# A change to a kernel

A Trainium2 kernel in Tile for eight cores. Each change is traced through the code before it is run; then its result is given, and at the end why.

## The inputs

From the reference program:

~~~python
D_MODEL = 1024
BATCH = 1
SEQ = 512
DEPTH = 2
HEAD_DIM = 64
SB_HEADS = 8
SB_WIDTH = SB_HEADS * HEAD_DIM
CONV_CH = 512
CONV_WIDTH = 3
ATT_HEADS = 16
KV_HEADS = 4
GQA_REP = ATT_HEADS // KV_HEADS
ATT_WIDTH = ATT_HEADS * HEAD_DIM
KV_WIDTH = KV_HEADS * HEAD_DIM
IDX_HEADS = 8
IDX_DIM = 64
TOPK_MAX = 256
REL_BUCKETS = 32
REL_MAX_DIST = 128
FFN_HIDDEN = ((-(-8 * D_MODEL // 3) + 255) // 256) * 256
QBLOCK = 128
EPS = 1e-6
N_EVEN = (DEPTH + 1) // 2
N_ODD = DEPTH // 2
EVEN_IN = 3 * SB_WIDTH + 3 * CONV_CH
ODD_IN = ATT_WIDTH + 2 * KV_WIDTH + IDX_HEADS * IDX_DIM + IDX_DIM + IDX_HEADS
kernel_name = "hybrid_stickbreak_shortconv_dsa_block"
_drawn_inputs = setup_float32
def setup_float32(seed: int = 0) -> dict:
    key = jax.random.key(0)
    ks = jax.random.split(key, 14)
    f32 = jnp.float32
    nrm = lambda k, shape, fan_in: jax.random.normal(k, shape, f32) * fan_in ** -0.5
    return {
        'x': jax.random.normal(ks[0], (BATCH, SEQ, D_MODEL), f32),
        'norm_mix': 1.0 + 0.01 * jax.random.normal(ks[1], (DEPTH, D_MODEL), f32),
        'norm_ffn': 1.0 + 0.01 * jax.random.normal(ks[2], (DEPTH, D_MODEL), f32),
        'ev_w_in': nrm(ks[3], (N_EVEN, D_MODEL, EVEN_IN), D_MODEL),
        'ev_conv_w': nrm(ks[4], (N_EVEN, CONV_WIDTH, CONV_CH), CONV_WIDTH),
        'ev_w_out': nrm(ks[5], (N_EVEN, SB_WIDTH + CONV_CH, D_MODEL), SB_WIDTH + CONV_CH),
        'od_w_in': nrm(ks[6], (N_ODD, D_MODEL, ODD_IN), D_MODEL),
        'od_q_gain': 1.0 + 0.01 * jax.random.normal(ks[7], (N_ODD, HEAD_DIM), f32),
        'od_k_gain': 1.0 + 0.01 * jax.random.normal(ks[8], (N_ODD, HEAD_DIM), f32),
        'od_w_out': nrm(ks[9], (N_ODD, ATT_WIDTH, D_MODEL), ATT_WIDTH),
        'rel_bias': 0.5 * jax.random.normal(ks[10], (REL_BUCKETS, ATT_HEADS), f32),
        'ffn_w_gate': nrm(ks[11], (DEPTH, D_MODEL, FFN_HIDDEN), D_MODEL),
        'ffn_w_up': nrm(ks[12], (DEPTH, D_MODEL, FFN_HIDDEN), D_MODEL),
        'ffn_w_down': nrm(ks[13], (DEPTH, FFN_HIDDEN, D_MODEL), FFN_HIDDEN),
    }
def setup_float32(seed=0):
    import zlib
    import numpy as np
    out = dict(_drawn_inputs(seed))
    spreads = {}
    factors = {'norm_mix': 3.191,
     'norm_ffn': 12.887,
     'od_q_gain': 48.44,
     'od_k_gain': 54.881,
     'rel_bias': 8.0}
    for name, (base, spread) in spreads.items():
        noise = np.random.default_rng([zlib.crc32(name.encode()), seed]).standard_normal(out[name].shape)
        drawn = base * np.exp(spread * noise) if base else spread * noise
        out[name] = __import__('jax').numpy.asarray(drawn.astype(out[name].dtype))
    for name, factor in factors.items():
        out[name] = (out[name] * factor).astype(out[name].dtype)
    return out
def setup_inputs():
    return {k: jnp.asarray(v).astype(jnp.bfloat16) for k, v in setup_float32(0).items()}
~~~

## The kernel

This version passes the check below. Parts that the changes do not touch are left out, as marked.

~~~python
import math
import numpy as np
import ml_dtypes
from contextlib import ExitStack
import concourse.bass as bass
from concourse import mybir
AF = mybir.ActivationFunctionType
ALU = mybir.AluOpType
AX = mybir.AxisListType
BF = mybir.dt.bfloat16
F16 = mybir.dt.float16
F32 = mybir.dt.float32
G = [list(range(8))]
CORE = ("core_a", "core_b", "hbm")
NEG = -1.0e30
EPS = 1e-6
ROUNDS = 7
HEADS = [(gp * 8 + r, gp * 8 + 4 + r) for gp in range(2) for r in range(4)]
# ... lines 19 to 26 left out
def _bucket_of(dist):
    d = np.maximum(dist, 1).astype(np.float32)
    large = 16 + (np.log(d / np.float32(16)) / np.float32(math.log(8.0)) * np.float32(16)).astype(np.int32)
    large = np.minimum(large, 31)
    return np.where(dist < 16, dist, large)
def _consts():
    i = np.arange(128)
    same = (i[:, None] % 64) == (i[None, :] % 64)
    block = ((i[:, None] // 64) == (i[None, :] // 64))
    ones = np.ones((128, 128))
    anti = ((i[:, None] // 16) == (i[None, :] // 16)) * ((i[:, None] % 16) + (i[None, :] % 16) == 15)
    pairT = np.zeros((128, 128))
    pairT[:64] = same[:64]
    tri = -8.0 * (i[:, None] >= i[None, :])
    cmask = np.where(i[:, None] < i[None, :], 0.0, NEG)
    pairn = same * np.where(i[None, :] < 64, 1.0, -1.0)
    sel = np.zeros((128, 4, 8, 16))
# ... lines 44 to 50 stand in the diff
    same = ((i[:, None] % 64) == (i[None, :] % 64)).astype(float)
    lo = -same * (i[:, None] >= 64)
    half = (i // 64)[:, None]
    off = np.zeros((128, ROUNDS + 1, 2))
    st = np.zeros((128, ROUNDS))
    for r in range(ROUNDS):
# ... lines 57 to 60 left out
    return np.concatenate([same, lo, off[:, 0] - 0.005, dif.reshape(128, -1), st], 1).astype(np.float32)
def kernel(tc, ins, outs):
# ... lines 63 to 65 left out
    ident_d = nc.inline_tensor(np.eye(128).astype(ml_dtypes.bfloat16), name="ident_c")
    cst_d = nc.inline_tensor(_consts(), name="cst")
    cstf_d = nc.inline_tensor(_constsf(), name="cstf")
    q_i = np.arange(512)
    causal_d = nc.inline_tensor(np.where(q_i[None, :] <= q_i[:, None], 0.0, NEG).astype(ml_dtypes.bfloat16), name="causal")
    onehot = np.zeros((32, 512), np.float32)
# ... lines 72 to 74 left out
    with es:
        W = es.enter_context(tc.sbuf_pool(name="w", bufs=1))
        A = es.enter_context(tc.sbuf_pool(name="a", bufs=1))
# ... lines 78 to 80 left out
        def ps(tag, shape=None, dt=F32):
            return P.tile(shape or [128, 512], dt, name="ps_" + tag, tag=tag)
        def sb(name, shape, dt=BF, tag=None):
            return A.tile(shape, dt, name=name, tag=tag or name)
        def fit(name, tag, cap, shape, dt=BF):
            t = A.tile([128, cap], dt, name=name, tag=tag)
            n = math.prod(shape[1:])
            ap = t[0:shape[0], 0:n]
            if len(shape) == 3:
                ap = ap.rearrange("p (a b) -> p a b", a=shape[1])
            elif len(shape) == 4:
                ap = ap.rearrange("p (a b c) -> p a b c", a=shape[1], b=shape[2])
            return ap
        pin = tc.keep_in_program_order
        def pin_pool():
            sends = [i for i in nc.cur_bb.bb.instructions if "RemoteDMA" in type(i).__name__]
            if len(sends) > 1:
                tc.add_manual_dep(sends[-1], sends[-2].name,
                                  mybir.DependencyInfo(mybir.DependencyClass.NoSync, mybir.DependencyReason.DATA), reason="send order")
# ... lines 100 to 104 left out
        xn = [fit(f"xn{i}", f"og{i}", 1024, [128, 1024]) for i in range(4)]
        ident_t = W.tile([128, 128], BF, name="ident")
        nc.gpsimd.dma_start(out=ident_t[:], in_=ident_d[:, :])
        ident = ident_t[:]
        gsrc = W.tile([32, 128], BF, name="gsrc")
        nc.scalar.dma_start(out=gsrc[0:16, :], in_=ins["norm_mix"].rearrange("l (k p) -> (l k) p", p=128))
        nc.scalar.dma_start(out=gsrc[16:32, :], in_=ins["norm_ffn"].rearrange("l (k p) -> (l k) p", p=128))
        for t in range(4):
            nc.sync.dma_start(out=xn[t][:], in_=x[0, t * 128:(t + 1) * 128, :])
        w0 = W.tile([128, 4096], BF, name="w0", tag="bias")[:, 0:3072].rearrange("p (k s c) -> p k s c", k=8, s=6)
        win = ins["ev_w_in"]
        for slot, sec in ((0, 0), (1, 3), (2, 1), (3, 4), (4, 2), (5, 5)):
# ... lines 117 to 131 stand in the diff
                nc.sync.dma_start(out=wo0[hf * 64:(hf + 1) * 64, 2 * q4:2 * q4 + 2, :],
                                  in_=ins["ev_w_out"][0, hf * 512 + q4 * 128:hf * 512 + (q4 + 1) * 128, :].rearrange("(c p) n -> p c n", p=64))
        wg = W.tile([128, 8, 384], BF, name="wg")
        wu = W.tile([128, 8, 384], BF, name="wu")
        wd = W.tile([128, 3, 1024], BF, name="wd")
        nc.gpsimd.memset(wg[:, :, 352:384], 0.0)
        nc.gpsimd.memset(wu[:, :, 352:384], 0.0)
        nc.gpsimd.memset(wd[96:128, 2, :], 0.0)
        def load_up(l, ks=range(4)):
            for k in ks:
                for t_, nm in ((wg, "ffn_w_gate"), (wu, "ffn_w_up")):
                    nc.sync.dma_start(out=t_[:, 2 * k:2 * k + 2, 0:352], in_=ins[nm][l, k * 256:(k + 1) * 256, :].rearrange("(k p) c -> p k c", p=128))
# ... lines 144 to 148 left out
        cstf = W.tile([128, 258 + 3 * ROUNDS], F32, name="cstf")
        cm = W.tile([64, 512], BF, name="cm")
        qkg = W.tile([128, 2], BF, name="qkg")
        rb = W.tile([32, 16], BF, name="rb")
        oh = W.tile([32, 512], BF, name="oh")
# ... lines 154 to 156 left out
        w1v = ins["od_w_in"][0].rearrange("(k p) c -> p k c", p=128)
        w1 = W.tile([128, 8, 2120], BF, name="w1")
        wid = W.tile([128, 8, 2, 64], BF, name="wid")
        gate_d = D.tile([8, 64], BF, name="gate_d")
        def after(n, ap):
            g = nc.sync.dma_start(out=gate_d[n:n + 1, 0:ap.shape[1]], in_=ap)
            return tc.issue_after(g.ins)
        epsb = W.tile([128, 1], F32, name="epsb")
        nc.vector.memset(epsb[:], EPS)
        warm = W.tile([128, 512], BF, name="warm")
        nc.vector.memset(warm[:], 0.0)
        def warmup(n, lhsT=None, rhs=None, tag="t1"):
            pw_ = ps(tag)
            for _ in range(n):
                nc.tensor.matmul(pw_[:] if lhsT is None else pw_[0:lhsT.shape[1], :], lhsT if lhsT is not None else warm[:, 0:128], rhs if rhs is not None else warm[:], start=True, stop=True)
        mm = lambda *a, **k: pin(nc.tensor.matmul(*a, **k))
# ... lines 173 to 177 left out
        ptb = [[ps("z%d" % (2 * h + k), [128, 4, 256], BF) for k in range(2)] for h in range(2)]
        xTh = [A.tile([128, 8, 256], BF, name=f"xT{h}", tag=("xT", "xTb")[h]) for h in range(2)]
        pw0 = ps("t1")
        def square(t, eng):
            junk = sb("junk%d" % (t % 2), [128, 1024], BF, tag=("hl", "hr")[t % 2])
            if eng == 0:
                act(junk[:], xn[t][:], AF.Square, accum_out=ss[:, t:t + 1])
            else:
                pin(dve.scalar_tensor_tensor(out=junk[:], in0=xn[t][:], scalar=1.0, in1=xn[t][:],
                                             op0=ALU.mult, op1=ALU.mult, accum_out=ss[:, t:t + 1]))
        def fill0(n):
            for _ in range(n):
                mm(pw0[:], warm[:, 0:128], warm[:], start=True, stop=True)
        def turn_x(t):
            h, o = divmod(t, 2)
            for kt in range(8):
                pin(nc.tensor.transpose(ptb[h][kt // 4][:, kt % 4, o * 128:(o + 1) * 128], xn[t][:, kt * 128:(kt + 1) * 128], ident))
        def copy_x(h, kt, eng):
            src, g = ptb[h][kt // 4][:, kt % 4, :], gT[:, kt:kt + 1]
            if eng == 0:
# ... lines 198 to 204 stand in the diff
        gT = W.tile([128, 32], F32, name="gT")
        turn_x(1)
# ... lines 207 to 219 stand in the diff
        rhi = A.tile([128, 4], BF, name="rhi")
        rlo = A.tile([128, 4], BF, name="rlo")
        pin(dve.tensor_copy(rhi[:], rs[:]))
        pin(dve.tensor_tensor(out=rlo[:], in0=rs[:], in1=rhi[:], op=ALU.subtract))
        def proj(pp, slots, h):
            for kt in range(8):
                mm(pp, w0[:, kt, slots, :], xTh[h][:, kt, :], start=kt == 0, stop=kt == 7)
        pA, pC = ps("b0"), ps("t0")
        pBs = [ps("b1", [128, 256]), ps("z3", [128, 256])]
        for h in range(2):
# ... lines 230 to 239 stand in the diff
        act(R[:], pR[:], AF.Copy)
        pin(nc.scalar.preload_act_table(AF.Softplus))
        AT = A.tile([128, 512], BF, name="AT")
        BT = A.tile([128, 512], BF, name="BT")
        pin(dve.tensor_tensor(out=AT[:], in0=pA[:], in1=R[:], op=ALU.mult))
        for h in range(2):
            c_ = slice(256 * h, 256 * h + 256)
            pin(dve.tensor_tensor(out=BT[:, c_], in0=pBs[h][:], in1=R[:, c_], op=ALU.mult))
        zt, spt = [], []
        for b in range(4):
            n = 512 - 128 * b
            z = ps("z%d" % b, [128, n])
            mm(z[:], BT[0:64, b * 128:(b + 1) * 128], AT[0:64, b * 128:512], start=True, stop=False, skip_group_check=True)
            mm(z[:, 0:128], ident, cmask, start=False, stop=True, skip_group_check=True)
            s_ = sb("sp%d" % b, [128, n], F16)
            act(s_[:], z[:], AF.Softplus, scale=0.125)
            zt.append(z)
            spt.append(s_)
        pin(nc.scalar.preload_act_table_set(LNEXP))
        proj(pC[:, 256:512], slice(4, 6), 1)
        h_ = slice(64, 128)
        cwf = A.tile([128, 3], F32, name="cwf")
        pin(dve.tensor_copy(cwf[h_], cw[h_]))
        CV = A.tile([128, 512], BF, name="CV", tag="catR")
        pin(dve.tensor_tensor(out=CV[:], in0=pC[:], in1=R[:], op=ALU.mult))
        pO = ps("b0", [64, 512])
        mm(pO[:], warm[:, 0:64], warm[:], start=True, stop=False, skip_group_check=True)
# ... lines 267 to 274 left out
                pV = ps("t1", [128, 4, 64], BF)
# ... lines 276 to 285 left out
        cat = A.tile([128, 512], BF, name="cat")
        gg = A.tile([128, 512], BF, name="gg")
        yy = fit("yy", "fsum0", 512, [128, 512], F32)
        pin(dve.tensor_tensor(out=gg[h_], in0=BT[h_], in1=CV[h_], op=ALU.mult))
        pin(dve.tensor_scalar_mul(yy[h_], gg[h_], cwf[h_, 2:3]))
        pin(dve.scalar_tensor_tensor(out=yy[h_, 1:512], in0=gg[h_, 0:511], scalar=cwf[h_, 1:2], in1=yy[h_, 1:512], op0=ALU.mult, op1=ALU.add))
        pin(dve.scalar_tensor_tensor(out=yy[h_, 2:512], in0=gg[h_, 0:510], scalar=cwf[h_, 0:1], in1=yy[h_, 2:512], op0=ALU.mult, op1=ALU.add))
        own = lambda ap: ap.rearrange("p (c s f) -> p c s f", c=4, s=8)
        cat4 = cat[:].rearrange("p (s c f) -> p c s f", s=8, c=4)
        pin(dve.tensor_tensor(out=cat4[h_], in0=own(AT[h_]), in1=own(yy[h_]), op=ALU.mult))
        act(cat4[0:64], own(pO[:]), AF.Copy)
        pxo = ps("t0", [128, 8, 64], BF)
        for kt in range(8):
            pin(nc.tensor.transpose(pxo[:, kt, :], xo[:, kt * 128:(kt + 1) * 128], ident[0:64, 0:64]))
        xoT = A.tile([128, 8, 64], BF, name="xoT")
        pin(dve.tensor_copy(xoT[:], pxo[:]))
        ebf = W.tile([16, 1024], BF, name="ebf")
        eps_ = ps("t1", [16, 512])
        mm(eps_[:], rb[:], oh[:], start=True, stop=True)
        nc.gpsimd.memset(ebf[:, 512:1024], NEG)
        ed = D.tile([16, 1024], BF, name="ed")
        pin(dve.tensor_copy(ebf[:, 0:512], eps_[:]))
        catR = A.tile([128, 8, 64], BF, name="catR")
        coll(catR[:], cat[:].rearrange("p (s f) -> p s f", s=8), rearrange="R p S f -> S p R f")
        with after(0, catR[0:1, 0, 0:16]):
# ... lines 311 to 315 left out
            for c in range(4):
                nc.sync.dma_start(out=cm[16 * c:16 * c + 16, :], in_=causal_d[bass.ds(pid * 16 + 128 * c, 16), :])
        warmup(3, lhsT=cat[:, 0:128], tag="t0")
        def count(rows):
            return len(range(64)[rows])
        class Norm:
            def __init__(self, gcol, name):
                self.gcol, self.name = gcol, name
# ... lines 324 to 334 stand in the diff
                for kt in range(*kts):
                    self.last = nc.tensor.matmul(self.pn[:, rows], ones, self.sq[:, kt, rows], start=kt == 0, stop=kt == 7, skip_group_check=True)
                    pin(self.last)
            def rstd(self):
                l_ = sb("nl", [128, 64], F32)
                self.r = sb("nr", [128, 64], F32)
                nc.scalar.activation(l_[:], self.pn[:], AF.Ln, bias=epsb[:], scale=1.0 / 1024)
                nc.scalar.activation(self.r[:], l_[:], AF.Exp, scale=-0.5)
            def apply(self, h, kts=(0, 8), rows=slice(0, 64)):
                (a, b) = kts
                nc.vector.tensor_tensor(out=h, in0=self.xg[:, a:b, rows],
                                        in1=self.r[:, rows].unsqueeze(1).to_broadcast([128, b - a, count(rows)]), op=ALU.mult)
        def out_proj(w_, a_, tags, xres, xout, nm):
            for hf, cs in enumerate(((0, 5), (5, 8))):
                po = ps(tags[hf], [128, cs[1] - cs[0], 64])
# ... lines 350 to 357 stand in the diff
        def ffn(RC, l, nm, more, back, steps, sems, outs_):
            NR = len(RC)
            nm.rstd()
            with tc.issue_after(nm.last.ins):
                warmup(5, tag="t0")
            tc.keep_in_program_order(nc.scalar.preload_act_table(AF.Silu))
            hs, halls = [], []
            for i, rows in enumerate(RC):
                h = fit(f"hs{l}_{i}", f"hs{i}", 160, [128, 8, count(rows)])
                nm.apply(h[:], rows=rows)
                hs.append(h)
                halls.append(fit(f"hall{l}_{i}", f"hall{i}", 1280, [128, 8, 8 * count(rows)]))
            if l == 0:
                with after(6, hs[-1][0:1, 0, 0:12]):
                    load_down(0)
            with tc.collective(replica_groups=G, shared_outs=[t[:] for t in halls] + outs_, sems=NR + sems) as cc:
# ... lines 374 to 376 left out
                warmup(3, lhsT=hs[0][:].rearrange("p k f -> p (k f)")[:, 0:64], tag="t0")
                more(cc, halls)
                hds = {}
                def front(i):
                    n = count(RC[i])
                    pg = ps(("b0", "z0")[i % 2], [128, 3, 8 * n])
                    pu = ps(("b1", "z1")[i % 2], [128, 3, 8 * n])
                    for m in range(3):
                        for pp, w_ in ((pg, wg), (pu, wu)):
                            for kt in range(8):
# ... lines 387 to 399 left out
        def down(part, hd, n, tags, act_only=False):
# ... lines 401 to 403 left out
            while ct < 8:
                c1 = min(ct + per, 8)
                pd = ps(tags[k % len(tags)], [128, c1 - ct, 8 * n])
# ... lines 407 to 409 left out
                dst, src = part(ct, c1, pd)
                if k % 2 == 0 or act_only:
                    pin(nc.scalar.activation(dst, src, AF.Copy))
# ... lines 413 to 416 left out
        RC0 = (slice(0, 12), slice(12, 32), slice(32, 52), slice(52, 64))
        NR = len(RC0)
        recs = [fit(f"rec0_{i}", f"rec{i}", 1280, [128, 8, 8 * count(r)]) for i, r in enumerate(RC0)]
# ... lines 420 to 422 left out
        bias = W.tile([128, 4096], BF, name="bias", tag="bias")[:].rearrange("p (k c) -> p k c", k=8)
        def back0(cc, i, hd):
            n = count(RC0[i])
            if i == 0:
                with after(1, hd[0:1, 0, 0:12]):
                    for k in range(4):
                        nc.sync.dma_start(out=w1[:, 2 * k:2 * k + 2, 1536:2120], in_=w1v[:, 2 * k:2 * k + 2, 1536:2120])
                    for d2 in range(2):
                        nc.sync.dma_start(out=wid[:, :, d2, :], in_=w1v[:, :, 2048:2112])
                    nc.sync.dma_start(out=ed[:], in_=ebf[:])
# ... lines 433 to 453 stand in the diff
            if not nm1:
                nm1.append(Norm(8, "h1"))
            if i < 2:
                psum = fit(f"fsum{i}", f"fsum{i}", (512, 160)[i], [128, 8, n], F32)
                pin(nc.vector.tensor_reduce(out=psum[:].rearrange("p c f -> p (c f)"), in_=recs[i][:].rearrange("p s f -> p f s"), op=ALU.add, axis=AX.X))
            else:
                psum = ps(("t0", "z1")[i - 2], [128, 8, n])
                for s in range(8):
                    pin(nc.tensor.matmul(psum[:], ident, recs[i][:, s, :], start=s == 0, stop=s == 7))
            pin(nc.vector.tensor_tensor(out=x2[:, :, rows], in0=psum[:], in1=x1[:, :, rows], op=ALU.add))
            nm1[0].feed(x2, rows=rows, mm=False)
        def sums0(cc, i):
            nm1[0].sums((0, 8), RC0[i])
        def fill(n):
            def f(cc, tag):
                wps = ps(tag)
                for _ in range(n):
                    pin(nc.tensor.matmul(wps[:], warm[:, 0:128], warm[:], start=True, stop=True))
            return f
        ffn(RC0, 0, nm, more0, back0,
            [("front", 0), ("front", 1), ("back", 0), ("front", 2), ("back", 1), (total0, 0), ("front", 3), (sums0, 0), ("back", 2), (total0, 1), ("back", 3),
             (sums0, 1), (total0, 2), (fill(2), "z0"), (total0, 3), (sums0, 2), (fill(2), "z0"), (sums0, 3)],
            NR, [t[:] for t in recs])
        nm = nm1[0]
        nm.rstd()
        with tc.issue_after(nm.last.ins):
            warmup(4, tag="b0")
        h1 = A.tile([128, 8, 64], BF, name="h1")
        for hf in range(2):
            nm.apply(h1[:, 4 * hf:4 * hf + 4, :], kts=(4 * hf, 4 * hf + 4))
        qi = A.tile([128, 4, 128], BF, name="qi")
        qb = A.tile([128, 8, 128], BF, name="qb")
        nc.gpsimd.memset(qi[:], 0.0)
        nc.gpsimd.memset(qb[:], 0.0)
# ... lines 488 to 494 stand in the diff
        kc = A.tile([128, 128], F32, name="kc")
        vO = A.tile([64, 256], BF, name="vO")
        wsel = A.tile([128, 4], F32, name="wsel")
        dwt = A.tile([128, 4, 128], BF, name="dwt")
        dwn = A.tile([128, 4, 128], BF, name="dwn")
        hsq = sb("hsq", [128, 512], BF)
        hl = sb("hl", [128, 512], F32)
        hr = sb("hr", [128, 512], F32)
        qs = sb("qs", [128, 512], F32)
# ... lines 504 to 506 left out
        offs = A.tile([128, ROUNDS * 3], F32, name="offs")
        base = A.tile([128, 1], F32, name="base")
        pre = A.tile([128, ROUNDS, 2], F32, name="pre")
        cntd = A.tile([128, ROUNDS], F32, name="cntd")
        cnta = A.tile([128, ROUNDS], F32, name="cnta")
# ... lines 512 to 517 stand in the diff
                mm(pw_[:], warm[:, 0:128], warm[:], start=True, stop=True)
        with tc.collective(replica_groups=G, shared_outs=[kiA[:], kA[:], vD[:]], sems=3) as cc:
            pk = ps("z0", [128, 64])
            for kt in range(8):
                mm(pk[:], wid[:, kt, :, :], h1[:, kt, :], start=kt == 0, stop=kt == 7)
            act(kiT[:], pk[:], AF.Copy)
            inc = cc.remote_dma_broadcast_einops(kiA[:], kiT[:], remote_sem=cc.sems[0], repeat="R p f -> S p R f")
            cc.wait_inc(cc.sems[0], inc, acquire=[kiA[:]])
            with after(3, kiA[0:1, 0, 0:16]):
                for gp in range(2):
                    for h in range(8):
                        ew = bass.AP(ed[:].tensor, (gp * 8 + h) * 1024, [[1, 16], [128, 4], [1, 624]])
                        nc.sync.dma_start(out=bias[16 * h:16 * h + 16, 4 * gp:4 * gp + 4, :], in_=ew[:, :, bass.ds(112 - pid * 16, 512)])
            pw = ps("z1", [128, 8])
            for h2 in range(2):
                for kt in range(8):
                    mm(pw[h2 * 64:h2 * 64 + 64, :], h1[:, kt, :], w1[:, kt, 2112:2120], start=kt == 0, stop=kt == 7)
            pqi = [ps("t0", [128, 2, 64]), ps("z2", [128, 2, 64])]
            for hp in range(4):
                for kt in range(8):
                    mm(pqi[hp // 2][:, hp % 2, :], w1[:, kt, 1536 + hp * 128:1536 + (hp + 1) * 128], h1[:, kt, :], start=kt == 0, stop=kt == 7)
            sc_ = 1.0 / math.sqrt(64 * 8)
# ... lines 540 to 550 stand in the diff
            pkk = ps("z1", [128, 128])
            for g in range(2):
                for kt in range(8):
                    mm(pkk[:, g * 64:(g + 1) * 64], w1[:, kt, 1024 + g * 128:1152 + g * 128], h1[:, kt, :], start=kt == 0, stop=kt == 7)
            act(kc[:], pkk[:], AF.Copy)
# ... lines 556 to 563 stand in the diff
                for _ in range(min(n, len(groups))):
                    j, h2 = groups.pop(0)
                    c0 = HEADS[j][h2] * 64
                    for kt in range(8):
                        mm(pq[h2 * 64:h2 * 64 + 64, j * 64:(j + 1) * 64], w1[:, kt, c0:c0 + 64], h1[:, kt, :], start=kt == 0, stop=kt == 7)
            rls = []
# ... lines 570 to 576 stand in the diff
                    pin(dve.tensor_scalar_max(rl[:], pdt[:], 0.0))
# ... lines 578 to 583 stand in the diff
            for hp in range(1, 4):
                score(psn, dwn, hp)
            act(hl[:, 0:128], pq[:, 384:512], AF.Ln, bias=epsb[:], scale=1.0 / 64)
            act(hr[:, 0:128], hl[:, 0:128], AF.Exp, scale=-0.5)
            pin(dve.scalar_tensor_tensor(out=kn[:], in0=kc[:], scalar=gq[:, 1:2], in1=hr[:, 0:128], op0=ALU.mult, op1=ALU.mult))
            inc = cc.remote_dma_broadcast_einops(kA, kn[:], remote_sem=cc.sems[1], repeat="R p f -> S p R f")
            pin_pool()
            cc.wait_inc(cc.sems[1], inc, acquire=[kA])
            pin(dve.reduce_max(out=rmx[:], in_=psn[:], axis=AX.X))
            for hp in range(1, 4):
                score(psc, dwt, hp)
            score(psc2, dwt, 0)
            prg = ps("t1", [128, 2])
            mm(prg[:, 0:1], cstf[:, 0:128], rmx[:], start=True, stop=True)
            mm(prg[:, 1:2], cstf[:, 128:256], rmx[:], start=True, stop=True)
            for hp in range(1, 4):
                score(psc2, dwt, hp)
            pin(dve.tensor_copy(rg[:], prg[:, 0:1]))
            pin(dve.scalar_tensor_tensor(out=thr[:, 0, :], in0=cstf[:, 256:258], scalar=rg[:], in1=prg[:, 1:2].to_broadcast([128, 2]), op0=ALU.mult, op1=ALU.add))
            q_proj(5)
            lg = {}
            def bias_mm(c, gps_, tag):
                w = 128 * (c + 1)
                pl = ps(tag, [128, len(gps_), w])
                flat = pl[:].rearrange("p a b -> p (a b)")
                if len(gps_) > 1:
                    mm(flat, warm[:, 0:128], warm[:, 0:2 * w], start=True, stop=False, skip_group_check=True)
                for k, gp in enumerate(gps_):
                    lg[c, gp] = pl[:, k, :]
                    mm(lg[c, gp], anti, bias[:, 4 * gp + 3 - c, 0:w], start=len(gps_) == 1, stop=False, skip_group_check=True)
            def qk_mm(c, gps_):
                for gp in gps_:
# ... lines 616 to 623 stand in the diff
            pnn = ps("t1", [128, ROUNDS])
            for r in range(ROUNDS):
                act(ja[:], psc2[:], AF.Sign, scale=-1.0, bias=thr[:, r, 1:2], accum_out=cnta[:, r:r + 1])
                pin(dve.tensor_scalar(out=jd[:], in0=psc[:], scalar1=thr[:, r, 0:1], scalar2=None, op0=ALU.is_ge, op1=ALU.add, accum_out=cntd[:, r:r + 1]))
                if r == 0:
                    pin(dve.tensor_scalar_mul(offs[:], cstf[:, 258:258 + 3 * ROUNDS], rg[:]))
                pin(dve.tensor_scalar(out=cnd[:, r, 0:1], in0=cntd[:, r:r + 1], scalar1=128.0, scalar2=None, op0=ALU.is_ge))
                pin(dve.tensor_scalar(out=cnd[:, r, 1:2], in0=cnta[:, r:r + 1], scalar1=256.0, scalar2=None, op0=ALU.is_le))
                mm(pnn[:, r:r + 1], same, cnd[:, r, 0:1], start=True, stop=False, skip_group_check=True)
                mm(pnn[:, r:r + 1], same, cnd[:, r, 1:2], start=False, stop=True, skip_group_check=True)
                pin(dve.tensor_scalar_add(pre[:, r, :], offs[:, 2 * r:2 + 2 * r], thr[:, r, 0:1]))
                if r + 1 < ROUNDS:
                    pin(dve.scalar_tensor_tensor(out=thr[:, r + 1, :], in0=pnn[:, r:r + 1].to_broadcast([128, 2]), scalar=stp(r), in1=pre[:, r, :], op0=ALU.mult, op1=ALU.add))
# ... lines 637 to 640 left out
                elif r == 2:
                    act(hsq[:], pq[:], AF.Square)
                    act(qs[:], pq[:], AF.Copy)
                    pss = ps("z2", [128, 512])
                    mm(pss[:], block, hsq[:], start=True, stop=True)
                    pv = ps("z1", [64, 256])
                    for kt in range(4):
                        mm(pv[:], h1[:, kt, :], w1[:, kt, 1280:1536], start=kt == 0, stop=kt == 7)
                elif r == 3:
# ... lines 650 to 656 stand in the diff
                    inc = cc.remote_dma_broadcast_einops(vD[:], vO[:], remote_sem=cc.sems[2], repeat="R p f -> S R p f")
                    pin_pool()
                    cc.wait_inc(cc.sems[2], inc, acquire=[vD[:]])
                    for q in range(8):
                        vload = nc.sync.dma_start(out=vS[16 * q:16 * q + 16, :, :], in_=vD[q].rearrange("(c f) n -> f c n", c=4))
                    for h2 in range(2):
                        s = slice(h2 * 64, h2 * 64 + 64)
# ... lines 664 to 670 stand in the diff
                    bias_mm(2, (0,), "z2")
                    bias_mm(2, (1,), "b0")
            pin(dve.scalar_tensor_tensor(out=base[:], in0=pnn[:, ROUNDS - 1:ROUNDS], scalar=stp(ROUNDS - 1), in1=pre[:, ROUNDS - 1, 0:1], op0=ALU.mult, op1=ALU.add))
        with tc.issue_after(vload.ins):
            wo1 = W.tile([128, 8, 1024], BF, name="wo1", tag="wo")
            for h2 in range(2):
                for q4 in range(2):
                    r0 = HEADS[4 * q4][h2] * 64
                    for q2 in range(2):
                        nc.sync.dma_start(out=wo1[h2 * 64:(h2 + 1) * 64, 4 * q4 + 2 * q2:4 * q4 + 2 * q2 + 2, :],
                                          in_=ins["od_w_out"][0, r0 + q2 * 128:r0 + (q2 + 1) * 128, :].rearrange("(c p) n -> p c n", p=64))
            load_up(1)
            load_down(1)
# ... lines 684 to 703 stand in the diff
        bias_mm(0, (0, 1), "t0")
        qk_mm(0, (0, 1))
        bias_mm(1, (0, 1), "z3")
        qk_mm(1, (0, 1))
        mask_mm(1, (0, 1), ul, False)
        mask_mm(3, (0, 1), vv, True)
        mask_mm(2, (0, 1), vv, True)
        mask_mm(1, (0, 1), vv, True)
        prs, pts, pat = {}, {}, [ps("b1", [128, 2, 4, 64]), None]
        def r_max(c, gp):
            q = 2 * c + gp
            pin(dve.reduce_max(out=nmx[:, q:q + 1], in_=lg[c, gp], axis=AX.X, negate=True))
        def expo(c, gp):
            q, w = 2 * c + gp, 128 * (c + 1)
            prs[q] = fit(f"pr{q}", ("part", "rec")[gp] + str(c), 1280, [128, w])
            act(prs[q], lg[c, gp], AF.Exp, bias=nmx[:, q:q + 1])
        def turn(c, gp, tag):
            q, n = 2 * c + gp, c + 1
            pts[q] = ps(tag, [128, n, 128], BF)
            for kt in range(n):
# ... lines 724 to 730 stand in the diff
                pin(dve.tensor_copy(prT[:], pts[q][:]))
            for h2 in range(2):
                s = slice(h2 * 64, h2 * 64 + 64)
                g = 2 * gp + h2
                for d in range(2):
                    for kt in range(n):
                        mm(pat[gp][s, d, :, 16 * c:16 * c + 16], ones[:, 0:64] if d else vS[:, kt, g * 64:(g + 1) * 64], prT[:, kt, s],
                           start=kt == 0, stop=kt == n - 1, skip_group_check=True)
        order = [(3, 0), (3, 1), (2, 0), (2, 1), (1, 0), (1, 1), (0, 0), (0, 1)]
        lden = fit("lden", "hl", 512, [128, 8, 64], F32)
        rden = fit("rden", "hr", 512, [128, 8, 64], F32)
        def settle(rows):
            for gp in range(2):
                act(lden[:, 4 * gp:4 * gp + 4, rows], pat[gp][:, 1, :, rows], AF.Ln)
            for gp in range(2):
                g4 = slice(4 * gp, 4 * gp + 4)
                act(rden[:, g4, rows], lden[:, g4, rows], AF.Exp, scale=-1.0)
# ... lines 748 to 761 stand in the diff
                dummies(1, "b0")
# ... lines 763 to 770 stand in the diff
        x3r = A.tile([128, 8, 64], BF, name="x3r")
        RC1 = (slice(0, 16), slice(16, 32), slice(32, 48), slice(48, 64, 2), slice(49, 64, 2))
        NR1 = len(RC1)
        recf = [fit(f"recf{i}", f"rec{i}", 1280, [128, 8, 8 * count(r)]) for i, r in enumerate(RC1)]
        outg = [fit(f"outg{i}", f"og{i}", 1024, [8 * count(r), 8, 128]) for i, r in enumerate(RC1)]
        def more1(cc, halls):
            nc.vector.tensor_copy(x3b[:], x3[:])
# ... lines 778 to 780 left out
        def back1(cc, i, hd):
            n = count(RC1[i])
            part = fit(f"part1_{i}", f"part{i}", 1280, [128, 8, 8 * n])
# ... lines 784 to 787 left out
            down(lambda c, d, pd: (part[:, c:d, :], pd[:]), hd, n,
                 ("z2", "z0", "z1", "b0") if i == NR1 - 1 else ("z3", "z2"), act_only=i in (1, 2, 3))
            inc = cc.remote_dma_broadcast_einops(recf[i][:], part[:], remote_sem=cc.sems[NR1 + i], rearrange="R p S f -> S p R f")
# ... lines 791 to 793 left out
        def total1(cc, i):
# ... lines 795 to 797 left out
            pin(nc.vector.tensor_reduce(out=fs[:], in_=recf[i][:].rearrange("p s f -> p f s"), op=ALU.add, axis=AX.X))
            pin(nc.vector.tensor_tensor(out=tots[i][:].rearrange("p (r f) -> p r f", r=8), in0=fs[:].rearrange("p (r f) -> p r f", r=8), in1=x3r[:, :, RC1[i]], op=ALU.add))
        def fin1(cc, i):
            n = count(RC1[i])
            pf = ps(("t0", "t1")[i % 2], [8 * n, 128])
# ... lines 803 to 820 left out
~~~

## The check

Each version is built for the chip and then run in the instruction-level simulator with its race detector on. The run must end, and the outputs must be finite and agree with the reference within bounds. A version can fail by a data race, a semaphore race, a deadlock, NaN or inf, wrong values, a read of memory that it has not written, or a refusal by the build. The simulator fills memory that was never written with NaN and refuses most reads of bytes that still belong to an earlier tile. Tile gives a tile its slot at its first write; tiles of one tag take their slots in the order in which the code first writes them, while other ready work may be reordered; a deadlock over slots is found when the kernel is built.

## Change 1, to the kernel above

~~~diff
--- before.py
+++ after.py
@@ -44,7 +44,9 @@
     for c in range(4):
         for f in range(16):
             sel[16 * c + f, c, :, f] = NEG
-    cols = [tri, -8.0 * ones, cmask, ones, block, anti, pairT, same, pairn, sel.reshape(128, 512)]
+            sel[64 + 16 * c + f, c, :, f] = NEG
+    carry = (i[:, None] < 64) * (i[None, :] == i[:, None] + 64)
+    cols = [tri, -8.0 * ones, cmask, ones, block, anti, pairT, same, pairn, sel.reshape(128, 512), carry]
     return np.concatenate(cols, 1).astype(ml_dtypes.bfloat16)
 def _constsf():
     i = np.arange(128)
@@ -117,15 +119,16 @@
             nc.sync.dma_start(
                 out=w0[:, :, slot, :],
                 in_=win[0, :, bass.ds(pid * 64 + sec * 512, 64)].rearrange("(k p) c -> p k c", p=128))
-        C = W.tile([128, 1664], BF, name="C")
+        C = W.tile([128, 1792], BF, name="C")
         nc.sync.dma_start(out=C[:, 0:384], in_=cst_d[:, 0:384])
         tri, m8, cmask, ones, block, anti, pairT, same, pairn = (C[:, 128 * k:128 * (k + 1)] for k in range(9))
-        sel = C[0:64, 1152:1664].rearrange("p (c m) -> p c m", c=4)
+        carry = C[:, 1664:1792]
+        sel = C[:, 1152:1664].rearrange("p (c m) -> p c m", c=4)
         cw = W.tile([128, 3], BF, name="cw")
         xo = A.tile([128, 1024], BF, name="xo", tag="qs")[0:64]
         for c in range(4):
             nc.sync.dma_start(out=xo[16 * c:16 * c + 16, :], in_=x[0, bass.ds(pid * 16 + 128 * c, 16), :])
-        nc.sync.dma_start(out=C[:, 384:1664], in_=cst_d[:, 384:1664])
+        nc.sync.dma_start(out=C[:, 384:1792], in_=cst_d[:, 384:1792])
         wo0 = W.tile([128, 8, 1024], BF, name="wo0", tag="wo")
         for hf in range(2):
             for q4 in range(4):
@@ -198,7 +201,7 @@
                 act(xTh[h][:, kt, :], src, AF.Copy, scale=g)
             else:
                 pin(dve.tensor_scalar_mul(xTh[h][:, kt, :], src, g))
-        fill0(4)
+        fill0(6)
         gps = ps("t0", [128, 32], BF)
         turn_x(0)
         pin(nc.tensor.transpose(gps[:], gsrc[:], ident[0:32, 0:32]))
@@ -207,13 +210,13 @@
         turn_x(2)
         turn_x(3)
         square(0, 0)
-        pin(dve.tensor_copy(gT[:], gps[:]))
+        act(gT[:], gps[:], AF.Copy)
         square(1, 1)
         for kt in range(8):
             copy_x(0, kt, 0 if kt < 4 else 1)
         square(2, 0)
         for kt in (4, 5, 6, 7, 0, 1, 2, 3):
-            copy_x(1, kt, 0 if kt in (0, 1) else 1)
+            copy_x(1, kt, 1)
         square(3, 0)
         act(lnv[:], ss[:], AF.Ln, bias=epsb[:], scale=1.0 / 1024)
         act(rs[:], lnv[:], AF.Exp, scale=-0.5)
@@ -230,10 +233,10 @@
             proj(pA[:, h * 256:(h + 1) * 256], slice(0, 2), h)
             if h == 0:
                 proj(pBs[0][:], slice(2, 4), 0)
-        pR = ps("t1", [128, 512])
-        for t in range(4):
-            for k, r_ in enumerate((rhi, rlo)):
-                mm(pR[:, t * 128:(t + 1) * 128], r_[:, t:t + 1].to_broadcast([128, 128]), ident, start=k == 0, stop=k == 1)
+                pR = ps("t1", [128, 512])
+                for t in range(4):
+                    for k, r_ in enumerate((rhi, rlo)):
+                        mm(pR[:, t * 128:(t + 1) * 128], r_[:, t:t + 1].to_broadcast([128, 128]), ident, start=k == 0, stop=k == 1)
         proj(pBs[1][:], slice(2, 4), 1)
         proj(pC[:, 0:256], slice(4, 6), 0)
         R = sb("R", [128, 512], F32, tag="hl")
@@ -324,11 +327,15 @@
                 self.pn = ps("t1", [128, 64])
                 self.xg = sb("xg", [128, 8, 64], F32)
                 self.sq = sb("sq", [128, 8, 64], BF)
-            def feed(self, xt, kts=(0, 8), rows=slice(0, 64), mm=True):
+            def feed(self, xt, kts=(0, 8), rows=slice(0, 64), mm=True, gain=True):
                 (a, b) = kts
                 pin(nc.scalar.activation(self.sq[:, a:b, rows], xt[:, a:b, rows], AF.Square))
                 if mm:
                     self.sums(kts, rows)
+                if gain:
+                    self.gain(xt, kts, rows)
+            def gain(self, xt, kts=(0, 8), rows=slice(0, 64)):
+                (a, b) = kts
                 pin(nc.vector.tensor_tensor(out=self.xg[:, a:b, rows], in0=xt[:, a:b, rows],
                                             in1=gT[:, self.gcol + a:self.gcol + b].unsqueeze(2).to_broadcast([128, b - a, rows.stop - rows.start]), op=ALU.mult))
             def sums(self, kts, rows):
@@ -350,8 +357,9 @@
                 for ct in range(*cs):
                     for c in range(8):
                         nc.tensor.matmul(po[:, ct - cs[0], :], w_[:, c, ct * 128:(ct + 1) * 128], a_[:, c, :], start=c == 0, stop=c == 7)
-                nc.vector.tensor_tensor(out=xout[:, cs[0]:cs[1], :], in0=po[:], in1=xres[:, cs[0]:cs[1], :], op=ALU.add)
-                nm.feed(xout, kts=cs)
+                pin(nc.vector.tensor_tensor(out=xout[:, cs[0]:cs[1], :], in0=po[:], in1=xres[:, cs[0]:cs[1], :], op=ALU.add))
+                nm.feed(xout, kts=cs, gain=False)
+            nm.gain(xout)
         x1 = A.tile([128, 8, 64], F32, name="x1")
         nm = Norm(16, "h0")
         out_proj(wo0, catR, ("b0", "b1"), xoT, x1, nm)
@@ -433,21 +441,18 @@
             part = fit(f"part0_{i}", f"part{i}", 1280, [128, 8, 8, n])
             down(lambda c, d, pd: (part[:, :, c:d, :], pd[:].rearrange("p c (s f) -> p s c f", s=8)), hd, n,
                  ("z2", "z3", "b0", "b1") if i == NR - 1 else ("z2", "z3"), act_only=i == 2)
-            if i < 2:
-                with after((2, 4)[i], part[0:1, 0, 7 * i, 0:12]):
+            if i != 2:
+                with after((2, 4, 0, 5)[i], part[0:1, 0, 7 if i else 0, 0:12]):
                     if i == 0:
                         for k in range(4):
                             nc.sync.dma_start(out=w1[:, 2 * k:2 * k + 2, 1024:1536], in_=w1v[:, 2 * k:2 * k + 2, 1024:1536])
-                    for k in (2 * i, 2 * i + 1):
+                    for k in ((0, 1), (2, 3), (), (4, 5, 6, 7))[i]:
                         nc.sync.dma_start(out=w1[:, k, 0:1024], in_=w1v[:, k, 0:1024])
             inc = cc.remote_dma_broadcast_einops(recs[i][:], part[:].rearrange("p s c f -> p s (c f)"), remote_sem=cc.sems[NR + i], rearrange="R p S f -> S p R f")
             cc.wait_inc(cc.sems[NR + i], inc, acquire=[recs[i][:]])
             pin_pool()
             if i == NR - 1:
                 tc.keep_in_program_order(nc.scalar.preload_act_table_set(LNEXP))
-                with after(5, recs[i][0:1, 0, 0:16]):
-                    for k in range(4, 8):
-                        nc.sync.dma_start(out=w1[:, k, 0:1024], in_=w1v[:, k, 0:1024])
         def total0(cc, i):
             rows = RC0[i]
             n = count(rows)
@@ -488,7 +493,7 @@
         gq = W.tile([128, 2], F32, name="gq")
         kiT = A.tile([128, 64], BF, name="kiT")
         kiA = A.tile([128, 8, 64], BF, name="kiA")
-        kA = fit("kA", "xT", 2048, [128, 8, 128])
+        kA = fit("kA", "xT", 4096, [128, 8, 128])
         vD = D.tile([8, 64, 256], BF, name="vD")
         vS = A.tile([128, 4, 256], BF, name="vS")
         kn = A.tile([128, 128], BF, name="kn")
@@ -512,6 +517,9 @@
         cnd = A.tile([128, ROUNDS, 2], BF, name="cnd")
         at = A.tile([128, 8, 64], BF, name="at")
         nmx = A.tile([128, 8], F32, name="nmx")
+        mm = lambda *a, **k: pin(nc.tensor.matmul(*a, **k))
+        act = lambda *a, **k: pin(nc.scalar.activation(*a, **k))
+        dve = nc.vector
         def dummies(n, tag):
             pw_ = ps(tag) if isinstance(tag, str) else tag
             for _ in range(n):
@@ -540,11 +548,12 @@
             pwv = pw[:].rearrange("p (a b) -> p a b", b=2)
             pin(dve.tensor_scalar_mul(wsel[0:64, :], pwv[0:64, :, 0], sc_))
             pin(dve.tensor_scalar_mul(wsel[64:128, :], pwv[64:128, :, 1], sc_))
+            for s in (slice(0, 64), slice(64, 128)):
+                act(qi[s, 0:2, s], pqi[0][s], AF.Copy)
             for hp in range(4):
                 pin(dve.tensor_scalar_mul(dwn[:, hp, :], pairn, wsel[:, hp:hp + 1]))
                 act(dwt[:, hp, :], same, AF.Copy, scale=wsel[:, hp:hp + 1])
             for s in (slice(0, 64), slice(64, 128)):
-                act(qi[s, 0:2, s], pqi[0][s], AF.Copy)
                 pin(dve.tensor_copy(qi[s, 2:4, s], pqi[1][s]))
             pin(dve.tensor_scalar_mul(gq[:, 0:1], qkg[:, 0:1], 0.125))
             pin(dve.tensor_tensor(out=gq[:, 1:2], in0=gq[:, 0:1], in1=qkg[:, 1:2], op=ALU.mult))
@@ -556,8 +565,6 @@
             act(hsq[:, 0:128], kc[:], AF.Square)
             psn = ps("t1", [128, 512])
             psc, psc2 = ps("b1", [128, 512]), ps("z3", [128, 512])
-            for p_ in (psc, psc2):
-                mm(p_[:], pairT[0:64, :], cm[:], start=True, stop=False, skip_group_check=True)
             pq = ps("b0", [128, 512])
             groups = [(j, h2) for j in range(8) for h2 in range(2)]
             def q_proj(n):
@@ -570,7 +577,7 @@
             for hp in range(4):
                 pdt = ps(("z0", "z1", "z2", "t0")[hp])
                 mm(pdt[:], qi[:, hp, :], kiA[:].rearrange("p r (c f) -> p c r f", c=4), start=True, stop=True)
-                rl = sb("rl%d" % hp, [128, 512], BF)
+                rl = fit("rl%d" % hp, "og%d" % hp, 1024, [128, 512])
                 if hp % 2 == 0:
                     act(rl[:], pdt[:], AF.Relu)
                 else:
@@ -578,6 +585,8 @@
                 rls.append(rl)
             def score(p_, w_, hp, first=False):
                 return mm(p_[:], w_[:, hp, :], rls[hp][:], start=first, stop=hp == 3, skip_group_check=True)
+            for p_ in (psc, psc2):
+                mm(p_[:], pairT[0:64, :], cm[:], start=True, stop=False, skip_group_check=True)
             mm(pq[:, 384:512], block, hsq[:, 0:128], start=True, stop=True)
             score(psn, dwn, 0, True)
             score(psc, dwt, 0)
@@ -616,8 +625,19 @@
                     mm(lg[c, gp], qb[:, 4 * gp + c, :], kA[:, :, gp * 64:(gp + 1) * 64].rearrange("p r (c f) -> p c r f", c=4)[:, 0:c + 1],
                        start=False, stop=c == 0, skip_group_check=True)
             def mask_mm(c, gps_, m, last):
+                w = 128 * (c + 1)
                 for gp in gps_:
-                    mm(lg[c, gp], sel[:, c, :], m[0:64, 0:128 * (c + 1)], start=False, stop=last, skip_group_check=True)
+                    mm(lg[c, gp][:, 0:min(w, 256)], sel[64:128, c, :], m[64:128, 0:min(w, 256)], start=False, stop=last, skip_group_check=True)
+                    if w > 256:
+                        mm(lg[c, gp][:, 256:w], sel[0:64, c, :], m[0:64, 0:w - 256], start=False, stop=last, skip_group_check=True)
+            psk = []
+            def cut_scores(h):
+                if h == 0:
+                    psk.append(ps("t0", [128, 256]))
+                s, c_ = slice(64 * h, 64 * h + 64), slice(256 - 256 * h, 512 - 256 * h)
+                mm(psk[0][s, :], pairT[0:64, s], cm[:, c_], start=True, stop=False, skip_group_check=True)
+                for hp in range(4):
+                    mm(psk[0][s, :], dwt[:, hp, s], rls[hp][:, c_], start=False, stop=hp == 3, skip_group_check=True)
             jd = sb("jd", [128, 512], BF, tag="AT")
             ja = sb("ja", [128, 512], BF, tag="BT")
             stp = lambda r: offs[:, 2 * ROUNDS + r:1 + 2 * ROUNDS + r]
@@ -650,7 +670,7 @@
                     act(hl[:], pss[:], AF.Ln, bias=epsb[:], scale=1.0 / 64)
                     for kt in range(4, 8):
                         mm(pv[:], h1[:, kt, :], w1[:, kt, 1280:1536], start=False, stop=kt == 7)
-                    dummies(1, "t0")
+                    cut_scores(0)
                 elif r == 4:
                     act(hr[:], hl[:], AF.Exp, scale=-0.5)
                     act(vO[:], pv[:], AF.Copy)
@@ -664,7 +684,8 @@
                         for gp in range(2):
                             v4 = lambda ap: ap[s, gp * 256:(gp + 1) * 256].rearrange("p (r c f) -> p c r f", r=4, c=4)
                             pin(nc.gpsimd.tensor_tensor(out=qb[s, gp * 4:gp * 4 + 4, s].rearrange("p c (r f) -> p c r f", r=4), in0=v4(qs), in1=v4(hr), op=ALU.mult))
-                    dummies(3, "t0")
+                    cut_scores(1)
+                    dummies(1, "z0")
                 elif r == 5:
                     bias_mm(3, (0,), "z0")
                     bias_mm(3, (1,), "z1")
@@ -684,20 +705,24 @@
         qk_mm(3, (0, 1))
         qk_mm(2, (0, 1))
         lo_ = base[:]
-        ul = sb("ul", [128, 512], BF, tag="cat")
-        us = sb("us", [128, 512], BF, tag="AT")
-        ee = sb("ee", [128, 512], BF, tag="gg")
-        cu = sb("cu", [128, 512], F16)
-        vv = sb("vv", [128, 512], BF, tag="catR")
+        psk = psk[0]
+        ul = sb("ul", [128, 256], BF)
+        ee = sb("ee", [128, 256], BF)
+        cu = sb("cu", [128, 256], F16)
+        vv = sb("vv", [128, 256], BF)
         hi_ = A.tile([128, 1], F32, name="hi_")
-        nlt = A.tile([128, 1], F32, name="nlt")
+        cts = A.tile([128, 2], F32, name="cts")
+        ctb = A.tile([128, 2], BF, name="ctb")
         room = A.tile([128, 1], F32, name="room")
+        prm = ps("t1", [128, 1])
         pin(dve.tensor_tensor(out=hi_[:], in0=lo_, in1=stp(ROUNDS - 1), op=ALU.add))
-        pin(dve.tensor_scalar(out=ul[:], in0=psc[:], scalar1=lo_, scalar2=None, op0=ALU.is_lt, op1=ALU.add, accum_out=nlt[:]))
-        act(us[:], psc2[:], AF.Sign, scale=-1.0, bias=hi_[:])
-        pin(dve.tensor_scalar(out=room[:], in0=nlt[:], scalar1=-1.0, scalar2=384.0, op0=ALU.mult, op1=ALU.add))
-        pin(dve.scalar_tensor_tensor(out=ee[:], in0=us[:], scalar=0.0, in1=ul[:], op0=ALU.is_gt, op1=ALU.subtract))
-        pin(dve.tensor_tensor_scan(out=cu[:, ::-1], data0=ee[:, ::-1], data1=warm[:], initial=0.0, op0=ALU.add, op1=ALU.add))
+        pin(dve.tensor_scalar(out=ul[:], in0=psk[:], scalar1=lo_, scalar2=None, op0=ALU.is_lt, op1=ALU.add, accum_out=cts[:, 0:1]))
+        pin(dve.scalar_tensor_tensor(out=ee[:], in0=psk[:], scalar=hi_[:], in1=ul[:], op0=ALU.is_lt, op1=ALU.subtract, accum_out=cts[:, 1:2]))
+        act(ctb[:], cts[:], AF.Copy)
+        mm(prm[:], same, ctb[:, 0:1], start=True, stop=False, skip_group_check=True)
+        mm(prm[:], carry, ctb[:, 1:2], start=False, stop=True, skip_group_check=True)
+        pin(dve.tensor_tensor_scan(out=cu[:, ::-1], data0=ee[:, ::-1], data1=warm[:, 0:256], initial=0.0, op0=ALU.add, op1=ALU.add))
+        pin(dve.tensor_scalar(out=room[:], in0=prm[:], scalar1=-1.0, scalar2=384.0, op0=ALU.mult, op1=ALU.add))
         pin(dve.scalar_tensor_tensor(out=vv[:], in0=cu[:], scalar=room[:], in1=ee[:], op0=ALU.is_le, op1=ALU.mult))
         mask_mm(3, (0, 1), ul, False)
         mask_mm(2, (0, 1), ul, False)
@@ -724,7 +749,7 @@
                 pin(nc.tensor.transpose(pts[q][:, kt, :], prs[q][:, kt * 128:(kt + 1) * 128], ident))
         def apply_v(c, gp, on_act):
             q, n = 2 * c + gp, c + 1
-            prT = A.tile([128, n, 128], BF, name=f"prT{q}", tag="prT%d" % (q % 3))
+            prT = A.tile([128, n, 128], BF, name=f"prT{q}", tag="prT%d" % (order.index((c, gp)) % 4))
             if on_act:
                 act(prT[:], pts[q][:], AF.Copy)
             else:
@@ -748,14 +773,16 @@
                 pin(dve.tensor_tensor(out=at[:, g4, rows], in0=pat[gp][:, 0, :, rows], in1=rden[:, g4, rows], op=ALU.mult))
         for k in range(len(order) + 3):
             if k < 8:
-                r_max(*order[k])
+                if k % 2 == 0:
+                    r_max(*order[k])
+                    r_max(*order[k + 1])
                 expo(*order[k])
             if k == 1:
                 pat[1] = ps("z0", [128, 2, 4, 64])
             if 1 <= k <= 8:
                 turn(*order[k - 1], ("t1", "z1", "z2")[(k - 1) % 3])
             if k >= 3:
-                apply_v(*order[k - 3], on_act=k - 3 in (3, 5))
+                apply_v(*order[k - 3], on_act=k - 3 == 4)
             if k in (0, 1, 2):
                 dummies((2, 1, 1)[k], pat[0][:].rearrange("p a b c -> p (a b c)"))
             elif k >= 4:
@@ -763,8 +790,8 @@
             if k == 8:
                 settle(slice(32, 64))
         settle(slice(0, 32))
-        dummies(3, "t0")
-        x3 = A.tile([128, 8, 64], F32, name="x3")
+        dummies(1, "t0")
+        x3 = A.tile([128, 8, 64], F32, name="x3", tag="x1")
         nm = Norm(24, "h2")
         out_proj(wo1, at, ("z1", "z2"), x2, x3, nm)
         x3b = A.tile([128, 8, 64], BF, name="x3b")
~~~

### Trace

**Step 1. Inventory, in diff order.**
- `_consts`: `sel` gains rows 64 to 127, and a `carry` block is appended.
- `C` grows from 1664 to 1792 columns. `sel` now covers all 128 partitions, and its load is wider.
- `fill0(6)`; the `gT` copy moves to ScalarE; all `copy_x(1, ...)` move to VectorE.
- `pR` (bank `t1`) is filled inside `h == 0`.
- `Norm.feed` is split into `feed` and `gain`; the `out_proj` add is pinned.
- `back0`: the `w1` loads for k 4 to 7 are gated on `part` at i=3.
- `kA` keeps tag `xT`, with cap 4096.
- `mm`, `act` and `dve` are rebound; the `qi` copies come earlier.
- The `psc`/`psc2` seeds come later; `rl` moves to tags `og0..3`.
- `mask_mm` is split by key half; `cut_scores` fills `psk` in `t0`.
- The r=3 and r=4 dummies change.
- The cut uses 256 columns, `cts`, `ctb` and `prm` (`t1`).
- `prT` takes four tags, `r_max` runs in pairs, and `x3` takes tag `x1`.

**Step 2. Constant columns.** Nine blocks of 128 end at 1152, `sel` adds 512 to reach 1664, and `carry` ends at 1792. `C[:, 0:384]` and `C[:, 384:1792]` together load all of that. Every new operand has a writer.

**Step 3. Start of the kernel.** Could the ScalarE write of `gT` come after a reader? `gps` is transposed first, then `act(gT[:], gps[:], AF.Copy)` precedes every `copy_x` in the code, so Tile records the dependence. `pR` takes `t1` from `pw0`. The printed code calls no `fill0` after `pR`, and `rhi`/`rlo` are computed before the loop. The second half of `pA` starts with `first_mm`, but the first half's group is finished, so its data stay. No slot cycle arises.

**Step 4. Norm.** The parameter `gain` hides no method, since the call is `self.gain(...)`. `nm.gain(xout)` writes `xg[:, 0:8, 0:64]` with `gT[:, gcol:gcol+8]`, before `apply` reads it. `feed(x2, rows=rows, mm=False)` keeps the default `gain=True`, so its `xg` rows are still filled.

**Step 5. Gates in back0.**
- i=0: gate row 2, `part[.., 0, 0:12]`, loads k 0 and 1.
- i=1: row 4, index 7, loads k 2 and 3.
- i=2: no gate.
- i=3: row 5, n=12, so `0:12` fits; loads k 4 to 7.

All eight k slices are loaded before `q_proj` reads them.

**Step 6. SBUF space and slots.** In bytes per partition, `kA` adds 4096, `C` 256, `ul`/`ee`/`cu`/`vv` net 1024, and `prT` 768 (1024+1024+768+768 against 1024+1024+768). That is 6144. Removed are the four `rl` tags at 4096 and `x3` at 2048, also 6144. Only `cts` and `ctb` against `nlt` remain, a few tens of bytes at most; the whole total cannot be formed. The `og` slots pass from `xn` to `rl` to `outg`, and `x1` is last read in `total0`, before `x3` is written.

**Step 7. The score banks.** `psc` (`b1`) and `psc2` (`z3`) are still seeded before their first `score(...)`, which has `start=False`. For `psk`, `cut_scores(0)` writes partitions 0 to 63 (quadrants 0, 1) with keys 256 to 511. `cut_scores(1)` writes 64 to 127 with keys 0 to 255. The zero regions are different quadrants, so neither start clears the other's bits. `bias_mm(0, (0, 1), "t0")` takes the bank only after `ul` and `ee` have read `psk`, and those reads do not depend on it.

**Step 8. Cut arithmetic.** Is the count right over two halves? `prm[m]` sums the below-`lo` counts of both halves through `same`. For m ≥ 64, `carry` adds the band count of keys 256 to 511. `room = 384 - prm` is then the total to cut for the tail half, and that less the tail's band for the head half. The counts are integers up to 256, exact in bf16. Does `accum_out` with `op1=ALU.subtract` sum by adding? `square` uses the same instruction with `op1=ALU.mult` and obtains a sum of squares, so the accumulator adds independently of `op1`. Each VectorE instruction reads one PSUM tensor at most. How `off` is filled is left out, but it starts as zeros and its last round lies outside `range(ROUNDS)`, which supports an equal base in both halves up to rounding. The arithmetic holds.

**Step 9. mask_mm, by hand.** For c=3, w=512, gp=0:
- First matmul: `sel[64:128, c, :]` and `m[64:128, 0:256]`, K=64 from partition 64. It writes columns 0 to 255 of the `z0` tile, on 128 partitions.
- Second matmul: `sel[0:64, c, :]` and `m[0:64, 0:256]`, K=64 from partition 0. It writes columns 256 to 511 of the same `z0` tile, on the same 128 partitions.

The indices are right: partition 64+q holds query q for keys 0 to 255, and the `sel` values match. For c=2 the second piece is `m[0:64, 0:128]` into columns 256 to 383 of its bank. For c=1, w is 256 and only the first piece exists.

**Step 10. Do the two matmuls of one bank run apart?** The stationary and moving operands start at partition 64 in one and 0 in the other, so they occupy different row tiles of one 64-row tiling. Part 3 of the Trainium skill's "TensorE: Matmul & The Clock Gate" describes matmuls on distinct row groups as concurrent, starting nanoseconds apart. "PSUM — Partial Sum Buffer" says two TensorE writes from different row tiles of one tiling mode into one bank and quadrant raise the collision error, and that software must synchronise them. Here both cover all four quadrants of one bank. `mm` only pins the order on the TensorE queue, and the second instruction follows immediately. No other engine's work and no semaphore stands between them. Issue order does not close this.

**Step 11. Was the hazard already there?** The removed line used `sel` from `C[0:64, ...]` with `m[0:64, ...]`, always row tile 0. The `pairT[0:64]` seeds also start at 0 and are followed by K=128 matmuls. `qk_mm` uses full K=128 with zero-padded `qb`. The new pair is the first printed place where row tiles 64 and 0 meet in a bank.

**Step 12. The tail.** `r_max` pairs at k=0,2,4,6 cover orders 0 to 7, each before its `expo`. `prT` tags go by position modulo 4. `order` is defined before `apply_v` runs. `prm` in `t1` is read by `room` before `turn` takes `t1`. These places hold.

**Step 13. Weighing.** Arithmetic, slots and gates hold. The one fault is in the split `mask_mm`: for c=3 and c=2, back-to-back writes from row tiles 64 and 0 go into one PSUM bank and the same quadrants, unordered except by the queue. It would first be met at `mask_mm(3, (0, 1), ul, False)`. The forecast is a PSUM bank conflict. What stays uncertain is whether the simulator's detector models concurrency between row tiles; if it does not, the values would come out right.

Verdict before the run: it fails with a data race (chance of passing: 47 in 100).

### Result

The version failed with a data race.

~~~text
concourse.bass_interp.WorkerRaceCondition: Worker process crashed during simulation: 3 (exit code 1), 4 (exit code 1)
Worker 3 raised bass_rust.PsumBankConflict: PSUM bank conflict (core 2): PE WRITE(ps_z0_1438) and the earlier PE WRITE(ps_z0_1438) both use PSUM bank 0, partitions 0-31, and nothing orders them: the earlier instruction is PE instruction #1652 and engine PE is only synchronized with PE instructions through #1638. PSUM collision: two Tensor Engine matmuls from different row tiles (stationary operands at SBUF partitions 64 and 0, tiling mode 64x128) write the same PSUM bank quadrant (partitions 0-127 and 0-127) without ordering. The PE array runs different row tiles of one tiling mode concurrentl [cut]
Prior Instruction I-1496 :  PE Matmult out=[dt.float32@ps_z0_1438_set:[[512, 128], [1, 256]]] in=[dt.bfloat16@ul_1478_set+16384:[[256, 64], [1, 256]], dt.bfloat16@C_128_set+116224:[[1792, 64], [1, 128]]] start_tensor_calc=False stop_tensor_calc=False tile_size=(64, 128) tile_position=(64, 0) ldweights=False  layer=timed_kernel
Current Instruction I-1497 :  PE Matmult out=[dt.float32@ps_z0_1438_set+256:[[512, 128], [1, 256]]] in=[dt.bfloat16@ul_1478_set:[[256, 64], [1, 256]], dt.bfloat16@C_128_set+1536:[[1792, 64], [1, 128]]] start_tensor_calc=False stop_tensor_calc=False tile_size=(64, 128) tile_position=(0, 0) ldweights=False  layer=timed_kernel
Prior Instruction Traceback:
File "kernel.py", line 727, in kernel
mask_mm(3, (0, 1), ul, False)
File "kernel.py", line 630, in mask_mm
mm(lg[c, gp][:, 0:min(w, 256)], sel[64:128, c, :], m[64:128, 0:min(w, 256)], start=False, stop=last, skip_group_check=True)
File "kernel.py", line 520, in <lambda>
mm = lambda *a, **k: pin(nc.tensor.matmul(*a, **k))
Current Instructio
~~~

## Trying a fix

Steps 10 and 13 already found it. The conflict is `ps_z0_1438`, PSUM bank 0, partitions 0-31: I-1496 (`sel[64:128]`, tile position (64, 0)) and I-1497 (`sel[0:64]`, position (0, 0)), with PE synchronized only through #1638. A repair must remove the two row tiles for `c` = 3 and 2, in `ul` and `vv`.

~~~diff
--- before.py
+++ after.py
@@ -626,9 +626,6 @@
                        start=False, stop=c == 0, skip_group_check=True)
             def mask_mm(c, gps_, m, last):
-                w = 128 * (c + 1)
                 for gp in gps_:
-                    mm(lg[c, gp][:, 0:min(w, 256)], sel[64:128, c, :], m[64:128, 0:min(w, 256)], start=False, stop=last, skip_group_check=True)
-                    if w > 256:
-                        mm(lg[c, gp][:, 256:w], sel[0:64, c, :], m[0:64, 0:w - 256], start=False, stop=last, skip_group_check=True)
+                    mm(lg[c, gp], sel[:, c, :], m[:, 0:128 * (c + 1)], start=False, stop=last, skip_group_check=True)
             psk = []
             def cut_scores(h):
@@ -707,8 +704,12 @@
         lo_ = base[:]
         psk = psk[0]
-        ul = sb("ul", [128, 256], BF)
+        ul = sb("ul", [128, 512], BF, tag="cat")
         ee = sb("ee", [128, 256], BF)
         cu = sb("cu", [128, 256], F16)
-        vv = sb("vv", [128, 256], BF)
+        vv = sb("vv", [128, 512], BF, tag="catR")
+        key_halves = ((slice(0, 64), slice(256, 512), slice(0, 256)), (slice(64, 128), slice(0, 256), slice(256, 512)))
+        for s, _, z_ in key_halves:
+            nc.gpsimd.memset(ul[s, z_], 0.0)
+            nc.gpsimd.memset(vv[s, z_], 0.0)
         hi_ = A.tile([128, 1], F32, name="hi_")
         cts = A.tile([128, 2], F32, name="cts")
@@ -717,6 +718,8 @@
         prm = ps("t1", [128, 1])
         pin(dve.tensor_tensor(out=hi_[:], in0=lo_, in1=stp(ROUNDS - 1), op=ALU.add))
-        pin(dve.tensor_scalar(out=ul[:], in0=psk[:], scalar1=lo_, scalar2=None, op0=ALU.is_lt, op1=ALU.add, accum_out=cts[:, 0:1]))
-        pin(dve.scalar_tensor_tensor(out=ee[:], in0=psk[:], scalar=hi_[:], in1=ul[:], op0=ALU.is_lt, op1=ALU.subtract, accum_out=cts[:, 1:2]))
+        for s, k_, _ in key_halves:
+            pin(dve.tensor_scalar(out=ul[s, k_], in0=psk[s, :], scalar1=base[s, :], scalar2=None, op0=ALU.is_lt, op1=ALU.add, accum_out=cts[s, 0:1]))
+        for s, k_, _ in key_halves:
+            pin(dve.scalar_tensor_tensor(out=ee[s, :], in0=psk[s, :], scalar=hi_[s, :], in1=ul[s, k_], op0=ALU.is_lt, op1=ALU.subtract, accum_out=cts[s, 1:2]))
         act(ctb[:], cts[:], AF.Copy)
         mm(prm[:], same, ctb[:, 0:1], start=True, stop=False, skip_group_check=True)
@@ -724,5 +727,6 @@
         pin(dve.tensor_tensor_scan(out=cu[:, ::-1], data0=ee[:, ::-1], data1=warm[:, 0:256], initial=0.0, op0=ALU.add, op1=ALU.add))
         pin(dve.tensor_scalar(out=room[:], in0=prm[:], scalar1=-1.0, scalar2=384.0, op0=ALU.mult, op1=ALU.add))
-        pin(dve.scalar_tensor_tensor(out=vv[:], in0=cu[:], scalar=room[:], in1=ee[:], op0=ALU.is_le, op1=ALU.mult))
+        for s, k_, _ in key_halves:
+            pin(dve.scalar_tensor_tensor(out=vv[s, k_], in0=cu[s, :], scalar=room[s, :], in1=ee[s, :], op0=ALU.is_le, op1=ALU.mult))
         mask_mm(3, (0, 1), ul, False)
         mask_mm(2, (0, 1), ul, False)
~~~

Each mask is now one matmul with K=128: `ul` and `vv` hold each half's 256 keys at their own columns and zeros elsewhere, so the idle `sel` rows add zero and only one row tile touches the bank. Tags `cat` and `catR` hold 1024 bytes each, so 1024 bytes per partition are freed. The new risks are those slots and the memsets. A later fault may have been hidden behind this one. Chance of passing: 83 in 100.

The patched version passed the check.

The run confirms that one K=128 matmul per mask and group passes, with the values within bounds; the patched version was not run on a chip. It cures the fault. It gives up the split in `mask_mm`, and the compact `ul` and `vv`, for four memsets and six VectorE instructions in place of three. The cause's "must remove the two row tiles" is too strong: ordering the pair would also satisfy the rule. The memsets and shared tags were not tested alone.

## Why change 1 failed

The deciding rule comes from the Trainium skill's "PSUM — Partial Sum Buffer": two TensorE writes from different row tiles of one tiling mode may not meet unordered in one bank and quadrant. Before the change, `sel` and `m` both started at partition 0, so the masks used a single row tile.

On a chip. The fault would do harm: the page measured error 1004 from 4 fp32 columns per matmul up, and these write 256 or 128. This kernel on a chip: not run.

The trace in hindsight. The forecast was right, and for the right cause. Steps 9 and 10 decided it, and step 11 rightly found the row tile at 0 in the removed line.

Recounted, these hold: 4096+256+1024+768 = 6144 against 4096+2048 = 6144; `C` ends at 1792; 512-128 = 384 matches `room`.

Step 8 rested partly on left-out lines that fill `off`, and inferred from `square` that `accum_out` adds whatever `op1` is. Step 6's claim that `x1` is last read in `total0` also passes over left-out lines. The patched version keeps `off`, both accumulators and the tag of `x3`, and agrees with the reference. The first result settles step 13's doubt: the detector does model row tiles.

To carry over. When matmuls with K below 128 contract over different partition ranges, as the pieces of a split matmul may, compare the start partitions of the stationary operands of those that write one PSUM bank and quadrant with nothing but the queue between them; disjoint columns and queue order do not separate different row tiles of one tiling mode.
